# A change to a kernel

A Trainium2 kernel in raw Bass. Each change is traced through the code before it is run; then its result is given, and at the end why.

## The inputs

From the reference program:

~~~python
D_MODEL = 1024
BATCH = 1
SEQ = 512
DEPTH = 2
DEC_BATCH = 8
DEC_SEQ = 8
PAST_LEN = 2048
PAGE_SIZE = 128
D_MIX = D_MODEL
RET_HEADS = 4
RET_DK = D_MIX // 2 // RET_HEADS
RET_DV = RET_DK
RET_WIDTH = RET_HEADS * RET_DV
RET_CHUNK = 128
MLA_HEADS = 4
MLA_NOPE = 128
MLA_ROPE = 64
MLA_DV = (D_MIX - RET_WIDTH) // MLA_HEADS
MLA_WIDTH = MLA_HEADS * MLA_DV
Q_RANK = 384
KV_RANK = 256
MLA_SCALE = (MLA_NOPE + MLA_ROPE) ** -0.5
ATTN_BLOCK = 128
ROPE_BASE = 10000.0
EPS = 1e-6
GN_EPS = 1e-5
NEG_INF = -1e30
IN_COLS = 2 * RET_HEADS * RET_DK + 2 * RET_WIDTH + Q_RANK + KV_RANK + MLA_ROPE + MLA_WIDTH
kernel_name = "hymba_retention_mla_decode_step"
_drawn_inputs = setup_inputs
def setup_inputs(seed: int = 0) -> dict:
    key = jax.random.key(seed)
    ks = jax.random.split(key, 24)
    f32 = jnp.float32
    n_pages = PAST_LEN // PAGE_SIZE
    n_used = DEC_BATCH * n_pages
    n_pool = n_used + n_used // 4
    def nrm(k, shape, scale):
        return jax.random.normal(k, shape, f32) * scale
    def gain(k, n):
        return 1.0 + 0.02 * jax.random.normal(k, (DEPTH, n), f32)
    page_table = jax.random.permutation(ks[0], n_pool)[:n_used].reshape(DEC_BATCH, n_pages).astype(jnp.int32)
    return {
        "x_prompt": nrm(ks[1], (BATCH, SEQ, D_MODEL), 1.0),
        "x_sample": nrm(ks[2], (DEC_BATCH, DEC_SEQ, D_MODEL), 1.0),
        "cache_ckv": nrm(ks[3], (DEPTH, n_pool, PAGE_SIZE, KV_RANK), 1.0),
        "cache_kpe": nrm(ks[4], (DEPTH, n_pool, PAGE_SIZE, MLA_ROPE), 1.0),
        "state_ret": nrm(ks[5], (DEPTH, DEC_BATCH, RET_HEADS, RET_DK, RET_DV), 0.5),
        "page_table": page_table,
        "norm_w": gain(ks[6], D_MODEL),
        "w_in": nrm(ks[7], (DEPTH, D_MODEL, IN_COLS), D_MODEL ** -0.5),
        "q_a_norm_w": gain(ks[8], Q_RANK),
        "w_qb": nrm(ks[9], (DEPTH, Q_RANK, MLA_HEADS * (MLA_NOPE + MLA_ROPE)), Q_RANK ** -0.5),
        "qn_w": gain(ks[10], MLA_NOPE),
        "qp_w": gain(ks[11], MLA_ROPE),
        "kv_a_norm_w": gain(ks[12], KV_RANK),
        "kp_w": gain(ks[13], MLA_ROPE),
        "w_kb": nrm(ks[14], (DEPTH, KV_RANK, MLA_HEADS * MLA_NOPE), KV_RANK ** -0.5),
        "kn_w": gain(ks[15], MLA_NOPE),
        "w_vb": nrm(ks[16], (DEPTH, KV_RANK, MLA_HEADS * MLA_DV), KV_RANK ** -0.5),
        "ret_gn_w": gain(ks[17], RET_WIDTH),
        "w_out": nrm(ks[18], (DEPTH, D_MIX, D_MODEL), D_MIX ** -0.5),
    }
def setup_inputs(seed=0):
    import zlib
    import numpy as np
    out = dict(_drawn_inputs(seed))
    spreads = {}
    factors = {'cache_ckv': 2.788,
     'cache_kpe': 5.388,
     'q_a_norm_w': 8.0,
     'qn_w': 8.0,
     'qp_w': 8.0,
     'kv_a_norm_w': 2.865,
     'kp_w': 2.754,
     'kn_w': 8.0,
     'ret_gn_w': 4.887}
    for name, (base, spread) in spreads.items():
        noise = np.random.default_rng([zlib.crc32(name.encode()), seed]).standard_normal(out[name].shape)
        drawn = base * np.exp(spread * noise) if base else spread * noise
        out[name] = __import__('jax').numpy.asarray(drawn.astype(out[name].dtype))
    for name, factor in factors.items():
        out[name] = (out[name] * factor).astype(out[name].dtype)
    return out
~~~

## The kernel

This version passes the check below. Parts that the changes do not touch are left out, as marked.

~~~python
import numpy as np
import concourse.bass as bass
from concourse import mybir
from concourse.alu_op_type import AluOpType as ALU
FP32 = mybir.dt.float32
FP32R = mybir.dt.float32r
INT32 = mybir.dt.int32
ACT = mybir.ActivationFunctionType
AX = mybir.AxisListType
P = 128
DEPTH, D, SEQ = 2, 1024, 512
NB, NT = 8, 8
PAGE, NPAGE, POOL = 128, 16, 160
H, DK = 4, 128
ROPE, QR, KVR = 64, 384, 256
TILES = SEQ // P + 1
S_TILE = TILES - 1
ST = NB * NT
TOK = SEQ + ST
DC = D // P
KC = KVR // P
QC = QR // P
HW = H * DK
C_K, C_V, C_GR, C_QL = HW, 2 * HW, 3 * HW, 4 * HW
# ... lines 25 to 39 left out
HQ = H * NT
LOG_G = np.log1p(-np.exp2(-5.0 - np.arange(H, dtype=np.float32))).astype(np.float32)
def rows(t):
    return ST if t == S_TILE else P
def constants():
# ... lines 45 to 53 left out
    place = np.stack([p, p % NT], 1).astype(np.float64) + 1.0
# ... lines 55 to 61 left out
    s = np.arange(ST)
    same = s[:, None] // NT == s[None, :] // NT
    step_mask = np.zeros((P, ST))
    step_mask[:ST] = same & (s[:, None] <= s[None, :])
    new_mask = np.zeros((P, NB, H, NT))
    new_mask[:ST] = np.where(same & (s[:, None] <= s[None, :]), 0.0, NEG).reshape(ST, NB, 1, NT)
    own = np.zeros((P, NB))
    own[:ST] = s[:, None] // NT == np.arange(NB)[None, :]
# ... lines 70 to 73 left out
    at, place_of, cols = 0, {}, []
# ... lines 75 to 81 left out
def build(nc, x_prompt, x_sample, cache_ckv, cache_kpe, state_ret, page_table, norm_w, w_in, q_a_norm_w,
          w_qb, qn_w, qp_w, kv_a_norm_w, kp_w, w_kb, kn_w, w_vb, ret_gn_w, w_out, const,
          y_prompt, y_sample, ckv_p, kpe_p, ret_p, ckv_s, kpe_s, ret_s):
    base = [(nc.sbuf_base + 63) // 64 * 64]
    def place(name, shape, dt=FP32, at=base):
        n = 4 * int(np.prod(shape[1:]))
        tensor = nc.alloc_sbuf_tensor_at(name, shape, dt, offset=at[0])
        at[0] += (n + 31) // 32 * 32
        return tensor
    z = place("z", [P, TILES, COLS])
    cst = place("cst", [P, CONST.shape[1]])
    def const_view(name):
        a, n = PLACE[name]
        return cst[:, a:a + n]
    ident, ones, neg_half = const_view("ident"), const_view("ones"), const_view("neg_half")
    norm_b = place("norm_b", [P, D])
    gn_b = place("gn_b", [P, HW])
    qa_b = place("qa_b", [P, QR])
    kva_b = place("kva_b", [P, KVR])
    qp_b = place("qp_b", [P, ROPE])
    kp_b = place("kp_b", [P, ROPE])
    qk_w = place("qk_w", [P, 2])
    qkn_w = place("qkn_w", [P, 1])
    wqb = place("wqb", [P, QC, H * (DK + ROPE)])
    wkb = place("wkb", [P, KC, HW])
    wq_hi = place("wq_hi", [P, KC, HQ + HW + HQ], FP32R)
    wq_lo = place("wq_lo", [P, KC, HQ + HW + HQ], FP32R)
    wvb = place("wvb", [P, KC, HW])
    pages = place("pages", [1, NB * NPAGE], INT32)
    stat = place("stat", [P, 64])
    rstat = place("rstat", [P, 64])
    pool_tmp = place("pool_tmp", [P, 64])
    A0 = base[0]
    at = [A0]
    hT_hi = place("hT_hi", [P, DC, TOK], FP32R, at)
    hT_lo = place("hT_lo", [P, DC, TOK], FP32R, at)
    raw = place("raw", [P, 4, 2, GW], FP32, at)
    W_HI1 = at[0] + 4 * DC * GW
    w_hi = place("w_hi", [P, 2, DC, GW], FP32R, at)
    w_lo = place("w_lo", [P, 2, DC, GW], FP32R, at)
    assert at[0] <= nc.sbuf_usable_end, at[0]
    at = [A0]
    qt32 = place("qt32", [P, KC, NB, H, NT], FP32, at)
    qt_hi = place("qt_hi", [P, KC, NB, H, NT], FP32R, at)
    qt_lo = place("qt_lo", [P, KC, NB, H, NT], FP32R, at)
    qp_s = place("qp_s", [P, NB, 2, H, NT], FP32, at)
    s_new = place("s_new", [P, NB, H, NT], FP32, at)
    olat = place("olat", [P, KC, H, ST], FP32, at)
    c_new = place("c_new", [P, KVR], FP32, at)
    D0 = at[0]
# ... lines 132 to 139 stand in the diff
    kpe = place("kpe", [P, TILES, ROPE], FP32, at)
    kpe_t = place("kpe_t", [P, 2, TILES, ROPE], FP32, at)
    assert KPE_AT >= W_HI1 - 4 * DC * GW and at[0] <= W_HI1
    gate = place("gate", [P, 2, 2 * HW], FP32, at)
    qlT = place("qlT", [P, 2, QC, P], FP32, at)
    sq = place("sq", [P, 2, H, DK + ROPE], FP32, at)
    qn = place("qn", [P, H, DK], FP32, at)
    qp = place("qp", [P, 3, H, ROPE], FP32, at)
    kn = place("kn", [P, H, DK], FP32, at)
    wkbT = place("wkbT", [P, H, KVR], FP32, at)
    assert at[0] <= nc.sbuf_usable_end, at[0]
    at = [E0]
    t1 = place("t1", [P, 2 * H, 2, DK // 2], FP32, at)
    t2 = place("t2", [P, 2 * H, 2, DK // 2], FP32, at)
    qkT = place("qkT", [P, 2 * H, P], FP32, at)
    am = place("am", [P, H, P], FP32, at)
    S_AT = at[0]
    S = place("S", [P, H, DK], FP32, at)
    assert W_HI1 <= S_AT and at[0] <= W_HI1 + 4 * DC * (OG[1] - OG[0])
    ks = place("ks", [P, H, DK], FP32, at)
    vm = place("vm", [P, NB, DK], FP32, at)
    oT = nc.alloc_sbuf_tensor_at("oT", [P, H, ST], FP32, offset=at[0])
    on = place("on", [P, HW], FP32, at)
    bn = place("bn", [P, H, 6], FP32, at)
    mv = place("mv", [P, H, 2], FP32, at)
    assert at[0] <= nc.sbuf_usable_end, at[0]
    mx = place("mx", [P, 16, 4], FP32, at)
    pr = place("pr", [P, SEQ], FP32, at)
    prT = place("prT", [P, SEQ], FP32, at)
    END = nc.sbuf_usable_end // 64 * 64
    S0_AT = END - 4 * H * NB * DK
    QK_AT = S0_AT - 2 * 4 * 2 * HW
    assert at[0] <= QK_AT, (at[0], QK_AT)
    S0 = nc.alloc_sbuf_tensor_at("S0", [P, H, NB, DK], FP32, offset=S0_AT)
    qk = nc.alloc_sbuf_tensor_at("qk", [P, 2, 2 * H, DK], FP32, offset=QK_AT)
    at = [D0]
    KP_AT = S0_AT - 4 * NPAGE * ROPE
    assert KP_AT >= QK_AT + 4 * 2 * HW and NPAGE * KVR <= H * NB * DK
    ckv = [nc.alloc_sbuf_tensor_at("ckv0", [P, NPAGE, KVR], FP32, offset=S0_AT),
           place("ckv1", [P, NPAGE, KVR], FP32, at)]
    kp = [nc.alloc_sbuf_tensor_at("kp0", [P, NPAGE, ROPE], FP32, offset=KP_AT),
          place("kp1", [P, NPAGE, ROPE], FP32, at)]
    cT_hi = place("cT_hi", [P, 2, 2 * KC, P], FP32R, at)
    cT_lo = place("cT_lo", [P, 2, 2 * KC, P], FP32R, at)
    ksq = place("ksq", [P, 2, 2, HQ + HW], FP32, at)
    kss = place("kss", [P, 2, HALF, H], FP32, at)
    kss_t = place("kss_t", [P, 2, 2, H], FP32, at)
    krs = place("krs", [P, 2, HALF, H], FP32, at)
    nope = place("nope", [P, 2, NPAGE, HQ], FP32, at)
# ... lines 189 to 197 left out
    at[0] = max(at[0], W_HI1)
# ... lines 199 to 204 left out
    ps = nc.alloc_psum_tensor("ps", [P, 8, 512], FP32)
# ... lines 206 to 224 left out
    stage = sem("stage_done")
# ... lines 226 to 269 left out
    def stage_end(eng, k):
        eng.drain()
        eng.sem_inc(stage, 1)
        eng.wait_ge(stage, len(engines) * (k + 1))
    def layer_end(eng, name):
        eng.drain()
# ... lines 276 to 280 left out
    def zc(t, c0, n):
        return z[0:rows(t), t, c0:c0 + n]
    @block.sync
    def _(sp):
# ... lines 285 to 307 left out
        def load_x(t):
            src = x_sample.rearrange("b t d -> (b t) d") if t == S_TILE else x_prompt[0, t * P:(t + 1) * P, :]
            sp.dma_start(zc(t, 0, D), src).then_inc(x_in[t], 16)
# ... lines 311 to 324 left out
        with sp.Fori(0, DEPTH) as L:
# ... lines 326 to 341 left out
            sp.dma_start(ckv_s[bass.ds(L, 1), :, :, :].rearrange("l b t k -> (l b t) k"),
                           zc(S_TILE, C_C, KVR)).then_inc(out_done, 16)
            sp.dma_start(kpe_s[bass.ds(L, 1), :, :, :].rearrange("l b t k -> (l b t) k"),
                           kpe[0:ST, S_TILE, :]).then_inc(out_done, 16)
# ... lines 346 to 377 left out
            sp.dma_start(z[0:ST, S_TILE, 0:D], ys_t).then_inc(xold_in, 16)
# ... lines 379 to 401 left out
            for g in range(3):
# ... lines 403 to 405 left out
                sp.dma_start(ys_t[:, cols], z[0:ST, S_TILE, cols]).then_inc(x_out, 16)
# ... lines 407 to 425 left out
    def _(pe):
# ... lines 427 to 448 left out
        with pe.Fori(0, DEPTH) as L:
# ... lines 450 to 468 left out
            first_group(lambda t: turn_tile(t, lambda t, c: zc(t, H0 + c * P, P), x_normed, x_turned, x_lo),
# ... lines 470 to 482 left out
            def latents(t):
# ... lines 484 to 487 left out
                for c in range(QC):
                    pe.transpose(ps[:, 0, c * P:c * P + n], zc(t, C_QL + c * P, P), ident[0:n, 0:n])
                pe.transpose(ps[0:ROPE, 0, QC * P:QC * P + n], kpe[0:n, t, :], ident[0:n, 0:n])
                for c in range(KC):
                    m = pe.transpose(ps[:, 1, c * P:c * P + n], zc(t, C_C + c * P, P), ident[0:n, 0:n])
                m.then_inc(lat_turned, 1)
            def q_project(t):
# ... lines 495 to 498 left out
                for half in range(2):
                    w = 2 * (DK + ROPE)
                    for c in range(QC):
                        m = pe.matmul(ps[0:n, 2 + half, 0:w], qlT[:, t % 2, c, 0:n],
                                      wqb[:, c, half * w:(half + 1) * w], start=c == 0, stop=c == QC - 1)
# ... lines 504 to 509 left out
                    pe.wait_ge(k_ok, t)
                    pe.wait_ge(v_kept, t)
                for bank, w in ((6, wkb), (7, wvb)):
                    if bank == 7 and t == S_TILE:
                        continue
                    for c in range(KC):
                        m = pe.matmul(ps[0:n, bank, :], cT[:, c, t * P:t * P + n], w[:, c, :],
                                      start=c == 0, stop=c == KC - 1)
                m.then_inc(kv_ps, 1)
            def q_turn(t):
                n = rows(t)
                pe.wait_ge(q_ok, t + 1)
                if t >= 1:
                    pe.wait_ge(k_kept, t)
                    pe.wait_ge(qp_kept, t)
                for h in range(H):
                    pe.transpose(ps[:, 4, h * P:h * P + n], qn[0:n, h, :], ident[0:n, 0:n])
                for h in range(H):
                    m = pe.transpose(ps[0:ROPE, 5, h * P:h * P + n], qp[0:n, 0, h, :], ident[0:n, 0:n])
                m.then_inc(q_turned, 1)
            def k_turn(t):
                pe.wait_ge(k_ok, t + 1)
                pe.wait_ge(q_kept, t + 1)
                for h in range(H):
                    m = pe.transpose(ps[:, 4, h * P:(h + 1) * P], kn[:, h, :], ident)
                m.then_inc(k_turned, 1)
            latents(0)
            for t in range(TILES + 1):
                if t < TILES:
                    q_project(t)
                    kv_project(t)
                if t + 1 < TILES:
                    latents(t + 1)
                if t >= 1:
                    q_turn(t - 1)
                    if t - 1 < S_TILE:
                        k_turn(t - 1)
            pe.wait_ge(q_kept, TILES)
            pe.wait_ge(qp_kept, TILES)
            pe.wait_ge(lat_turned, TILES)
            pe.wait_ge(lat_kept, 3 * TILES)
            for c in range(KC):
                for h in range(H):
                    n = c * H + h
                    m = pe.matmul(ps[:, 0, n * ST:(n + 1) * ST], wkbT[:, h, c * P:(c + 1) * P],
                                  qnT[:, h, SEQ:TOK], start=True, stop=True)
            m.then_inc(absorb_ps, 1)
            pe.wait_ge(absorb_kept, 3)
            pe.wait_ge(q_ok, TILES)
# ... lines 559 to 565 stand in the diff
            def ret_turn(k):
                n = rows(mix_tile(k))
                pe.wait_ge(roped, k + 1)
                if k >= 1:
                    pe.wait_ge(r_kept, k)
                    pe.wait_ge(up_ok, k)
                for j in range(2 * H):
                    m = pe.transpose(ps[:, j // H, (j % H) * P:(j % H) * P + n], qk[0:n, k % 2, j, :],
                                     ident[0:n, 0:n])
                m.then_inc(r_turned, 1)
            def ret_scores(k):
                n = rows(mix_tile(k))
                pe.wait_ge(r_kept, k + 1)
                if k >= 1:
                    pe.wait_ge(a_ok, k)
                if k >= 2:
                    pe.wait_ge(s_ok, k - 1)
                for h in range(H):
                    m = pe.matmul(ps[0:n, 2, h * P:h * P + n], qkT[:, H + h, 0:n], qkT[:, h, 0:n],
                                  start=True, stop=True)
                m.then_inc(a_ps, 1)
            def step_read():
                pe.wait_ge(s0_in, 16 * H)
                for h in range(H):
                    for b in range(NB):
                        m = pe.matmul(ps[:, 0, h * ST + b * NT:h * ST + (b + 1) * NT], S0[:, h, b, :],
                                      qkT[:, h, b * NT:(b + 1) * NT], start=True, stop=True)
                m.then_inc(qs_ps, 1)
            def step_update(h):
                pe.wait_ge(vm_ok, h + 1)
                pe.wait_ge(ks_kept, 1)
                pe.wait_ge(qs_kept, 1)
                for half in range(2):
                    m = pe.matmul(ps[:, half, :], ks[0:ST, h, :],
                                  vm[0:ST, 4 * half:4 * half + 4, :].rearrange("p b e -> p (b e)"),
                                  start=True, stop=True)
                m.then_inc(up_ps, 1)
            def ret_out(k):
                t = mix_tile(k)
                n = rows(t)
                pe.wait_ge(a_ok, k + 1)
                if k == 0:
                    pe.wait_ge(qs_kept, 1)
                else:
                    pe.wait_ge(r_norm, k)
                if k >= 2:
# ... lines 612 to 618 stand in the diff
                        m = pe.matmul(o, qkT[:, h, 0:n], S[:, h, :], start=False, stop=True)
                m.then_inc(o_ps, 1)
                if k >= 1:
                    for h in range(H):
                        m = pe.matmul(ps[:, 2, h * DK:(h + 1) * DK], qk[0:n, k % 2, H + h, :],
                                      zc(t, C_V + h * DK, DK), start=True, stop=True)
                    m.then_inc(kvs_ps, 1)
            def scores(n):
                i, h = divmod(n, H)
                if n >= 2:
                    pe.wait_ge(p_ok, n - 1)
                keys = (i + 1) * P
                pe.matmul(ps[:, 4 + n % 2, 0:keys], qnT[:, h, i * P:(i + 1) * P], knT[:, h, 0:keys],
                          start=True, stop=False)
                pe.matmul(ps[:, 4 + n % 2, 0:keys], qpT[:, h, i * P:(i + 1) * P], kpeT[:, 0:keys],
                          start=False, stop=True).then_inc(sc_ps, 1)
            def turn_probs(n):
                i = n // H
                pe.wait_ge(p_ok, n + 1)
                if n >= 1:
                    pe.wait_ge(pT_kept, n)
                for j in range(i + 1):
                    m = pe.transpose(ps[:, 6, j * P:(j + 1) * P], pr[:, j * P:(j + 1) * P], ident)
                m.then_inc(pT_ps, 1)
            def attend(n):
                i, h = divmod(n, H)
                pe.wait_ge(pT_kept, n + 1)
                if n >= 1:
                    pe.wait_ge(po_ok, n)
                for j in range(i + 1):
                    m = pe.matmul(ps[:, 7, 0:DK], prT[:, j * P:(j + 1) * P],
                                  V[:, j, h * DK:(h + 1) * DK], start=j == 0, stop=j == i)
                m.then_inc(po_ps, 1)
            def attn_step(n):
                if n + 1 < NBLK:
                    scores(n + 1)
                if n < NBLK:
                    turn_probs(n)
                if n >= 1:
                    attend(n - 1)
            scores(0)
            for n in range(STEPS[0]):
                attn_step(n)
            ret_turn(0)
            for k in range(TILES):
                n0 = STEPS[k]
                ret_scores(k)
                if k == 0:
# ... lines 667 to 725 left out
            def tail_attend(s, b):
                pe.wait_ge(pr_ok, s + 1)
                for n in range(KT):
                    r = ST if n == NPAGE else P
# ... lines 730 to 778 left out
            for h in range(H):
                for c in range(KC):
                    m = pe.matmul(ps[0:ST, 0, h * DK:(h + 1) * DK], olat[:, c, h, :], wvb[:, c, h * DK:(h + 1) * DK],
# ... lines 782 to 797 left out
            first_group(lambda t: turn_tile(t, lambda t, c: zc(t, (C_GR if c < 4 else C_GA) + (c % 4) * P, P),
# ... lines 799 to 805 left out
    def _(act):
        def keep_hi(t, turned, kept, scale):
            n = rows(t)
            for half in range(2):
                u = 2 * t + half
                act.wait_ge(turned, u + 1)
                act.activation(hT_hi[:, 4 * half:4 * half + 4, t * P:t * P + n],
                               ps[:, 5 + u % 3, :].rearrange("p (c n) -> p c n", c=4)[:, :, 0:n],
                               ACT.Copy, scale=scale).then_inc(kept, 1)
        act.wait_ge(const_in, 16)
        act.wait_ge(cleared, 1)
        with act.Fori(0, DEPTH) as L:
            def square_x(t):
                act.wait_ge(x_in[t], 16)
                act.activation(zc(t, D, D), zc(t, 0, D), ACT.Square, accum_out=stat[0:rows(t), t:t + 1])
                act.drain()
                act.sem_inc(x_sq, 1)
            def split(g, par, first):
                for k in range(4):
                    if k == 0 and not first:
                        act.wait_ge(z_in_psum, (g - 1) * TILES)
                    act.wait_ge(raw_in[k], 16 * (g + 1))
                    act.activation(w_hi[:, par, 2 * k:2 * k + 2, :], raw[:, k, :, :], ACT.Copy).then_inc(w_hi_ok, 1)
            square_x(0)
            split(0, 0, True)
            square_x(1)
            square_x(2)
            for t in range(TILES):
                keep_hi(t, x_turned, x_hi, 1.0)
                if t + 3 < TILES:
                    square_x(t + 3)
            split(1, 1, True)
            with act.Fori(1, NG // 2) as i:
                split(i * 2, 0, False)
                split(i * 2 + 1, 1, False)
            for t in range(TILES):
                n = rows(t)
                act.wait_ge(z_kept, (NG - 2) * TILES + t + 1)
                for k, (c0, w) in enumerate(((C_QL, QR), (C_C, KVR), (C_KPE, ROPE))):
                    act.activation(ps[0:n, 5 + k, 0:w], zc(t, c0, w), ACT.Square,
                                   accum_out=stat[0:n, k * 8 + t:k * 8 + t + 1]).then_inc(lat_sq, 1)
                act.drain()
            stage_end(act, 0)
            act.wait_ge(wsmall_in, 16 * SMALL)
            act.wait_ge(wkbT_ps, 1)
            act.activation(wkbT[:, :, :].rearrange("p h (c k) -> p (h c k)", c=KC),
                           ps[:, 6:8, :].rearrange("p b n -> p (b n)"), ACT.Copy).then_inc(wkbT_kept, 1)
            act.activation(wq_hi[:, :, HQ:HQ + HW], wkb[:, :, :], ACT.Copy).then_inc(wkb_hi_ok, 1)
            def gates(t):
                n = rows(t)
                if t >= 2:
                    act.wait_ge(gate_ok, t - 1)
                for k, c0 in enumerate((C_GR, C_GA)):
                    m = act.activation(gate[0:n, t % 2, k * HW:(k + 1) * HW], zc(t, c0, HW), ACT.Tanh, scale=0.5)
                m.then_inc(gate_tanh, 1)
            act.wait_ge(qkn_ok, 1)
            def keep_latents(t):
                n = rows(t)
                act.wait_ge(lat_turned, t + 1)
                if t >= 2:
                    act.wait_ge(q_ps, t - 1)
# ... lines 867 to 873 stand in the diff
                               ACT.Copy).then_inc(lat_kept, 1)
            def post_a(t):
                n = rows(t)
                act.wait_ge(q_ps, t + 1)
                if t >= 1:
                    act.wait_ge(k_ss, t)
                act.activation(sq[0:n, :, :, :].rearrange("p a h k -> p (a h k)")[:, 0:768].rearrange("p (b n) -> p b n", b=2),
                               ps[0:n, 2:4, 0:384], ACT.Square).then_inc(q_sq, 1)
                act.wait_ge(kv_ps, t + 1)
                act.activation(sq[0:n, 1, 0:4, 0:DK], ps[0:n, 6, :].rearrange("p (h k) -> p h k", h=H), ACT.Square)\
                    .then_inc(k_sq, 1)
                if t < S_TILE:
                    act.activation(V[:, t, :], ps[:, 7, :], ACT.Copy).then_inc(v_kept, 1)
            def post_b(t):
                n = rows(t)
                act.wait_ge(q_turned, t + 1)
# ... lines 890 to 896 stand in the diff
                    for half in range(2):
                        m = act.activation(qp_s[half * ROPE:(half + 1) * ROPE, :, half, :, :].rearrange("p b h q -> p h b q"),
                                       ps[0:ROPE, 5, :].rearrange("p (h n) -> p h n", h=H)[:, :, 0:n]
                                       .rearrange("p h (b q) -> p h b q", b=NB), ACT.Copy)
                    m.then_inc(qp_kept, 1)
                else:
                    act.drain()
                    act.sem_inc(qp_kept, 1)
                    act.wait_ge(k_turned, t + 1)
                    act.activation(knT[:, :, t * P:(t + 1) * P],
                                   ps[:, 4, :].rearrange("p (h n) -> p h n", h=H), ACT.Copy).then_inc(k_kept, 1)
            keep_latents(0)
            for t in range(TILES + 1):
                if t < TILES:
                    post_a(t)
                if t + 1 < TILES:
                    keep_latents(t + 1)
                if t >= 1:
                    post_b(t - 1)
                if t < TILES:
                    gates(t)
            act.wait_ge(absorb_ps, 1)
            for c in range(KC):
                act.activation(qt32[:, c, :, :, :].rearrange("p b h q -> p h b q"),
                               ps[:, 0, c * H * ST:(c + 1) * H * ST].rearrange("p (h b q) -> p h b q", h=H, b=NB),
                               ACT.Copy).then_inc(absorb_kept, 1)
            act.drain()
            act.activation(qt_hi[:, :, :, :, :].rearrange("p c b h q -> p (c b h q)"),
                           qt32[:, :, :, :, :].rearrange("p c b h q -> p (c b h q)"), ACT.Copy)\
                .then_inc(absorb_kept, 1)
            stage_end(act, 1)
            def ret_keep(k):
                n = rows(mix_tile(k))
                act.wait_ge(r_turned, k + 1)
                if k >= 1:
                    act.wait_ge(o_ps, k)
                act.activation(qkT[:, :, 0:n], ps[:, 0:2, :].rearrange("p b (h n) -> p (b h) n", h=H)[:, :, 0:n],
                               ACT.Copy).then_inc(r_kept, 1)
            def step_scale(h):
                act.wait_ge(up_ok, h + 1)
                act.activation(S0[:, h, :, :], S0[:, h, :, :], ACT.Copy, scale=float(np.exp(NT * np.float64(LOG_G[h]))))\
                    .then_inc(up_scaled, 1)
            def attn_step(n):
                if n == NBLK:
                    return
                i = n // H
                act.wait_ge(sc_max, n + 1)
                if n >= 1:
# ... lines 945 to 950 left out
                act.activation(prT[:, 0:(i + 1) * P], ps[:, 6, 0:(i + 1) * P], ACT.Copy).then_inc(pT_kept, 1)
# ... lines 952 to 955 left out
            act.activation(ks[0:ST, :, :], qk[0:ST, 0, H:2 * H, :], ACT.Copy).then_inc(ks_kept, 1)
            act.wait_ge(qs_ps, 1)
            act.activation(oT[:, :, :].rearrange("p h n -> p (h n)"), ps[:, 0, 0:H * ST], ACT.Copy).then_inc(qs_kept, 1)
# ... lines 959 to 970 left out
            def keep_pair(n, q, first):
# ... lines 972 to 975 left out
                act.activation(cT_hi[:, par, :, :].rearrange("p a n -> p (a n)"), ps[:, 0, :], ACT.Copy)\
                    .then_inc(c_hi_ok, 1)
                act.wait_ge(kp_turned, n + 1)
                act.activation(kpT[:, par, :], ps[:, 5, 0:P], ACT.Copy).then_inc(kpT_ok, 1)
            def square_pair(n, seq, b, q, first):
# ... lines 981 to 983 left out
                for j in range(2):
# ... lines 985 to 988 left out
                    act.activation(nope[:, b, 2 * q + j, :], src, ACT.Copy).then_inc(kk_kept, 1)
                act.wait_ge(rp_ps, n + 1)
                act.activation(rot[:, b, 2 * q:2 * q + 2, :].rearrange("p n c -> p (n c)"), ps[:, 6, 0:2 * HQ],
                               ACT.Copy).then_inc(rp_kept, 1)
# ... lines 993 to 1013 left out
            def split_out(g):
# ... lines 1015 to 1017 left out
                for k in range(4):
# ... lines 1019 to 1024 left out
                    act.activation(w_hi[:, g % 2, 2 * k:2 * k + 2, 0:n],
                                   raw[:, k, :, 0:n] if g else wout0[:, k, :, :], ACT.Copy).then_inc(w_hi_ok, 1)
# ... lines 1027 to 1033 left out
    def _(dve):
# ... lines 1035 to 1044 left out
        dve.memset(z[ST:P, S_TILE, :], 0.0)
        dve.memset(stat[:, :], 0.0)
        dve.drain()
        dve.sem_inc(cleared, 2)
        dve.wait_ge(const_in, 16)
        with dve.Fori(0, DEPTH) as L:
            dve.wait_ge(norm_in, 16)
            def norm(t):
                n = rows(t)
                dve.wait_ge(x_rs, t + 1)
                dve.scalar_tensor_tensor(out=zc(t, H0, D), in0=zc(t, 0, D), scalar=rstat[0:n, t:t + 1],
# ... lines 1056 to 1084 left out
            def latents(t):
                n = rows(t)
                dve.wait_ge(lat_rs, t + 1)
                for c0, w, col, gain in ((C_KPE, ROPE, 16, kp_b), (C_QL, QR, 0, qa_b), (C_C, KVR, 8, kva_b)):
                    dve.scalar_tensor_tensor(out=zc(t, c0, w), in0=zc(t, c0, w), scalar=rstat[0:n, col + t:col + t + 1],
                                             in1=gain[0:n, :], op0=ALU.mult, op1=ALU.mult)
                dve.drain()
                kz = zc(t, C_KPE, ROPE).rearrange("p (a k) -> p a k", a=2)
# ... lines 1093 to 1096 left out
                dve.drain()
                dve.tensor_tensor(kpe[0:n, t, 0:half], kpe_t[0:n, 0, t, 0:half], kpe_t[0:n, 1, t, half:ROPE], ALU.subtract)
                dve.tensor_tensor(kpe[0:n, t, half:ROPE], kpe_t[0:n, 0, t, half:ROPE], kpe_t[0:n, 1, t, 0:half], ALU.add)
                dve.drain()
# ... lines 1101 to 1107 left out
            def post_q(t):
# ... lines 1109 to 1113 left out
                dve.drain()
# ... lines 1115 to 1128 left out
                dve.drain()
# ... lines 1130 to 1132 left out
                dve.drain()
# ... lines 1134 to 1138 left out
                dve.drain()
                dve.tensor_tensor(qp[0:n, 0, :, 0:half], qp[0:n, 1, :, 0:half], qp[0:n, 2, :, half:ROPE], ALU.subtract)
                dve.tensor_tensor(qp[0:n, 0, :, half:ROPE], qp[0:n, 1, :, half:ROPE], qp[0:n, 2, :, 0:half], ALU.add)
                dve.drain()
# ... lines 1143 to 1151 left out
            def gates(t):
                n = rows(t)
                dve.wait_ge(gate_tanh, t + 1)
                for k, c0 in enumerate((C_GR, C_GA)):
                    dve.scalar_tensor_tensor(out=zc(t, c0, HW), in0=gate[0:n, t % 2, k * HW:(k + 1) * HW],
                                             scalar=1.0, in1=zc(t, c0, HW), op0=ALU.add, op1=ALU.mult)
                dve.drain()
                dve.tensor_tensor(zc(t, C_GR, HW), zc(t, C_GR, HW), gn_b[0:n, :], ALU.mult).then_inc(gate_ok, 1)
# ... lines 1160 to 1162 left out
            dve.tensor_copy(c_new[0:ST, :], zc(S_TILE, C_C, KVR))
# ... lines 1164 to 1171 left out
            sn = s_new[0:ST, :, :, :].rearrange("p b h q -> p (b h q)")
            for b in range(NB):
                dve.tensor_tensor(s_new[0:ST, b, :, :],
                                  ps[0:ST, 2, b * HQ:(b + 1) * HQ].rearrange("p (h q) -> p h q", h=H),
                                  rstat[0:ST, 32:36].rearrange("p (h o) -> p h o", o=1).to_broadcast((ST, H, NT)),
                                  ALU.mult)
            dve.drain()
            dve.tensor_tensor(sn, ps[0:ST, 3, 0:NB * HQ], sn, ALU.add)
            dve.drain()
            dve.tensor_tensor(sn, sn, const_view("new_mask")[0:ST, :], ALU.add)
            stage_end(dve, 1)
            def rope_qk(k):
# ... lines 1184 to 1195 left out
                dve.drain()
# ... lines 1197 to 1199 left out
            def ret_mask(k):
# ... lines 1201 to 1205 left out
                dve.tensor_tensor(am[0:n, :, 0:n],
# ... lines 1207 to 1209 left out
            def ret_state(k):
# ... lines 1211 to 1214 left out
                dve.drain()
                for h in range(H):
                    dve.bn_aggr(mv[0:n, h, :], bn[0:n, h, :])
                dve.drain()
                dve.sem_inc(r_mean, 1)
                if k >= 1:
                    dve.wait_ge(kvs_ps, k)
                    kv = ps[:, 2, :].rearrange("p (h k) -> p h k", h=H)
                    dec = const_view("chunk_decay").rearrange("p (h o) -> p h o", o=1).to_broadcast((P, H, DK))
                    if k == 1:
                        dve.tensor_tensor(S[:, :, :], kv, dec, ALU.mult).then_inc(s_ok, 1)
                    else:
                        dve.tensor_tensor(S[:, :, :], kv, S[:, :, :], ALU.add)
                        dve.drain()
                        dve.tensor_tensor(S[:, :, :], S[:, :, :], dec, ALU.mult).then_inc(s_ok, 1)
            def ret_norm(k):
                n = rows(mix_tile(k))
                dve.wait_ge(r_rs, k + 1)
                if k >= 1:
                    dve.wait_ge(y_ret, k)
                for h in range(H):
                    m = dve.tensor_scalar(on[0:n, h * DK:(h + 1) * DK], ps[0:n, 3, h * DK:(h + 1) * DK],
                                          mv[0:n, h, 0:1], rstat[0:n, 40 + h:41 + h], ALU.subtract, ALU.mult)
                m.then_inc(r_norm, 1)
            def step_add(h):
                dve.wait_ge(up_ps, h + 1)
                dve.tensor_tensor(S0[:, h, :, :].rearrange("p b e -> p (b e)"),
                                  ps[:, 0:2, :].rearrange("p b n -> p (b n)"),
                                  S0[:, h, :, :].rearrange("p b e -> p (b e)"), ALU.add).then_inc(up_ok, 1)
            def attn_max(n):
                i = n // H
                dve.wait_ge(sc_ps, n + 1)
                diag = ps[:, 4 + n % 2, i * P:(i + 1) * P]
                dve.tensor_tensor(diag, diag, const_view("future"), ALU.add)
                dve.drain()
                dve.tensor_reduce(mx[:, n, 0:1], ps[:, 4 + n % 2, 0:(i + 1) * P], AX.X, ALU.max)
                dve.drain()
                dve.tensor_scalar(mx[:, n, 1:2], mx[:, n, 0:1], -SCALE, None, ALU.mult).then_inc(sc_max, 1)
            def attn_out(n):
                i, h = divmod(n, H)
                dve.wait_ge(po_ps, n + 1)
                dve.reciprocal(mx[:, n, 3:4], mx[:, n, 2:3])
                dve.drain()
                y = z[:, i, C_GA + h * DK:C_GA + (h + 1) * DK]
                dve.scalar_tensor_tensor(out=y, in0=ps[:, 7, 0:DK], scalar=mx[:, n, 3:4], in1=y,
                                         op0=ALU.mult, op1=ALU.mult).then_inc(po_ok, 1)
            def attn_step(n):
                if n + 1 < NBLK:
# ... lines 1263 to 1268 stand in the diff
                attn_step(n)
            for k in range(TILES):
                n0 = STEPS[k]
                ret_mask(k)
                attn_step(n0)
                if k + 1 < TILES:
                    rope_qk(k + 1)
                ret_state(k)
                attn_step(n0 + 1)
                if k < H:
                    step_add(k)
                attn_step(n0 + 2)
                ret_norm(k)
                for n in range(n0 + 3, STEPS[k + 1]):
                    attn_step(n)
            stage_end(dve, 2)
            for b in range(2):
                dve.memset(Ssc[ST:P, b, NPAGE, :], NEG)
            def keep_pair(n, q, first):
                par = q % 2
                dve.wait_ge(c_hi_ok, n + 1)
                dve.tensor_tensor(cT_lo[:, par, :, :].rearrange("p a n -> p (a n)"), ps[:, 0, :],
                                  cT_hi[:, par, :, :].rearrange("p a n -> p (a n)").bitcast(FP32),
                                  ALU.subtract).then_inc(c_lo_ok, 1)
            def beside_w(seq, b):
                c0 = b * (HQ + HW)
                for dst, src in ((wq_hi, qt_hi), (wq_lo, qt_lo)):
                    m = dve.tensor_copy(dst[:, :, c0:c0 + HQ],
                                        src[:, :, bass.ds(seq, 1), :, :].rearrange("p c b h q -> p c (b h q)")
                                        .bitcast(FP32))
                m.then_inc(qs_ok, 1)
            def sum_pair(n, b, q):
                dve.wait_ge(kk_sq, n * 2 + 2)
                hs, k = divmod(q, PAIRS // 2)
                c0 = HQ * (1 - b)
                dve.tensor_reduce(kss[:, hs, 2 * k:2 * k + 2, :],
                                  ksq[:, q % 2, :, c0:c0 + HW].rearrange("p j (h k) -> p j h k", h=H),
                                  AX.X, ALU.add).then_inc(kk_ss, 1)
            def half_scores(s, b, hs):
                dve.wait_ge(rp_kept, s * PAIRS + (hs + 1) * (PAIRS // 2))
                dve.wait_ge(kk_rs, s * PAIRS + (hs + 1) * (PAIRS // 2))
                half = slice(hs * HALF, (hs + 1) * HALF)
                dve.tensor_tensor(Tn[:, :, :].rearrange("p n (h q) -> p n h q", h=H),
                                  nope[:, b, half, :].rearrange("p n (h q) -> p n h q", h=H),
                                  krs[:, hs, :, :].rearrange("p n (h o) -> p n h o", o=1).to_broadcast((P, HALF, H, NT)),
                                  ALU.mult)
                dve.drain()
                dve.tensor_tensor(Ssc[:, b, half, :], rot[:, b, half, :], Tn[:, :, :], ALU.add).then_inc(ds_ok, 1)
                dve.drain()
            def tail_max(s, b):
                src = s_new[0:ST, bass.ds(s, 1), :, :].rearrange("p b h q -> p (b h q)")
                dve.tensor_copy(Ssc[0:ST, b, NPAGE, :], src)
                dve.drain()
                dve.tensor_reduce(m1[:, :], Ssc[:, b, :, :].rearrange("p n c -> p c n"), AX.X, ALU.max)\
                    .then_inc(m1_ok, 1)
            def tail_diag(s):
                dve.wait_ge(m1_turned, s + 1)
                dve.tensor_reduce(m2[:, :], ps[0:HQ, 7, 0:P], AX.X, ALU.max)
                dve.drain()
# ... lines 1328 to 1337 left out
            def tail_divide(s):
                dve.wait_ge(den_ps, s + 1)
                dve.reciprocal(rden[:, :], ps[0:HQ, 7, P + HQ + KVR:P + HQ + KVR + 1])
                dve.drain()
# ... lines 1342 to 1389 left out
            dve.tensor_tensor(zc(S_TILE, C_GA, HW), ps[0:ST, 0, :], zc(S_TILE, C_GA, HW), ALU.mult)
            dve.drain()
            dve.sem_inc(y_ready, TILES)
            stage_end(dve, 3)
            def split_out(g):
                n = OG[g + 1] - OG[g]
                for k in range(4):
                    dve.wait_ge(w_hi_ok, 4 * (NG + g) + k + 1)
                    dve.tensor_tensor(w_lo[:, g % 2, 2 * k:2 * k + 2, 0:n],
                                      raw[:, k, :, 0:n] if g else wout0[:, k, :, :],
                                      w_hi[:, g % 2, 2 * k:2 * k + 2, 0:n].bitcast(FP32), ALU.subtract)\
                        .then_inc(w_lo_ok, 1)
            split_out(0)
            for t in range(TILES):
                keep_lo(t, y_turned, y_hi, y_lo, 0.5)
            split_out(1)
            dve.wait_ge(xold_in, 32)
            for g in range(3):
                if g == 1:
                    split_out(2)
                n_cols = OG[g + 1] - OG[g]
                for t in range(TILES):
                    n = rows(t)
                    dve.wait_ge(out_ps, TILES * g + t + 1)
                    x = zc(t, OG[g], n_cols)
                    dve.tensor_tensor(x, ps[0:n, t, 0:n_cols], x, ALU.add).then_inc(x_new, 1)
            layer_end(dve, "vector")
    @block.gpsimd
    def _(pool):
        def inv_root(dst, src, tmp, n, mean, eps, done, rows_=P):
            pool.tensor_scalar(tmp, src, mean, eps, ALU.mult, ALU.add)
            pool.drain()
            nh = neg_half[0:rows_, 0:1]
            shape = dst.shape
            if len(shape) == 3:
                nh = nh.rearrange("p (a b) -> p a b", a=1)
            m = pool.tensor_tensor(dst, tmp, nh.to_broadcast(tuple(shape)), ALU.pow)
            if done is not None:
                m.then_inc(done, 1)
        pool.wait_ge(const_in, 16)
        pool.wait_ge(cleared, 1)
        with pool.Fori(0, DEPTH) as L:
            for t in range(TILES):
                pool.wait_ge(x_sq, t + 1)
                inv_root(rstat[:, t:t + 1], stat[:, t:t + 1], pool_tmp[:, t:t + 1], 1, 1.0 / D, EPS, x_rs)
            for t in range(TILES):
                pool.wait_ge(lat_sq, 3 * (t + 1))
                for k, w in enumerate((QR, KVR, ROPE)):
                    c = slice(8 * k + t, 8 * k + t + 1)
                    inv_root(rstat[:, c], stat[:, c], pool_tmp[:, c], 1, 1.0 / w, EPS, None)
                pool.drain()
# ... lines 1441 to 1446 stand in the diff
                inv_root(rstat[0:n, 24:28], stat[0:n, 24:28], pool_tmp[0:n, 24:28], 4, 1.0 / DK, EPS, None, n)
                inv_root(rstat[0:n, 28:32], stat[0:n, 28:32], pool_tmp[0:n, 28:32], 4, 1.0 / ROPE, EPS, q_rs, n)
                pool.wait_ge(k_ss, t + 1)
                if t >= 1:
                    pool.wait_ge(k_ok, t)
                inv_root(rstat[0:n, 32:36], stat[0:n, 32:36], pool_tmp[0:n, 32:36], 4, 1.0 / DK, EPS, k_rs, n)
            pool.wait_ge(out_done, 16 * 4)
            stage_end(pool, 1)
            def rope_sin(k):
                t = mix_tile(k)
                n = rows(t)
                if k >= 1:
                    pool.wait_ge(rope_mix, k)
                src = z[0:n, t, 0:2 * HW].rearrange("p (a k) -> p a k", k=DK // 2)
                tab = const_view("sin_r")[0:n, t * 64:(t + 1) * 64].rearrange("p (o k) -> p o k", o=1)
                pool.tensor_tensor(t2[0:n, :, :, :].rearrange("p h a k -> p (h a) k"), src,
                                   tab.to_broadcast((n, 4 * H, DK // 2)), ALU.mult).then_inc(rope2, 1)
            def decay_qk(k):
                n = rows(mix_tile(k))
                pool.wait_ge(rope_mix, k + 1)
                kind = 1 if k == 0 else 0
                dec = const_view("decay")[0:n, kind * 2 * H:(kind + 1) * 2 * H].rearrange("p (h o) -> p h o", o=1)
                pool.tensor_tensor(qk[0:n, k % 2, :, :], qk[0:n, k % 2, :, :], dec.to_broadcast((n, 2 * H, DK)),
                                   ALU.mult).then_inc(roped, 1)
            def ret_root(k):
                n = rows(mix_tile(k))
                pool.wait_ge(r_mean, k + 1)
                if k >= 1:
                    pool.wait_ge(r_norm, k)
                inv_root(rstat[0:n, 40:44], mv[0:n, :, 1], pool_tmp[0:n, 40:44], 4, 1.0, GN_EPS, r_rs, n)
            def ret_y(k):
                t = mix_tile(k)
                pool.wait_ge(r_norm, k + 1)
                pool.tensor_tensor(zc(t, C_GR, HW), zc(t, C_GR, HW), on[0:rows(t), :], ALU.mult).then_inc(y_ret, 1)
            def step_mask(h):
                if h >= 1:
                    pool.wait_ge(up_ps, h)
                v = zc(S_TILE, C_V + h * DK, DK).rearrange("p (o k) -> p o k", o=1)
                own = const_view("own")[0:ST, :].rearrange("p (b o) -> p b o", o=1)
                pool.tensor_tensor(vm[0:ST, :, :], v.to_broadcast((ST, NB, DK)),
                                   own.to_broadcast((ST, NB, DK)), ALU.mult).then_inc(vm_ok, 1)
            rope_sin(0)
            decay_qk(0)
            step_mask(0)
            for k in range(TILES):
                if k + 1 < TILES:
                    rope_sin(k + 1)
                    decay_qk(k + 1)
                ret_root(k)
# ... lines 1496 to 1503 left out
            def pair_norms(n, s, q, first):
# ... lines 1505 to 1509 left out
                pool.drain()
                pool.tensor_tensor(tmp, tmp, spread_col(key_mean[:, 1:2]), ALU.add)
                pool.drain()
# ... lines 1513 to 1528 left out
_OUTS = [(1, SEQ, D), (NB, NT, D), (DEPTH, 1, SEQ, KVR), (DEPTH, 1, SEQ, ROPE), (DEPTH, 1, H, DK, DK),
# ... lines 1530 to 1544 left out
~~~

## The check

Each version is built for the chip and then run in the instruction-level simulator with its race detector on. The run must end, and the outputs must be finite and agree with the reference within bounds. A version can fail by a data race, a semaphore race, a deadlock, NaN or inf, wrong values, a read of memory that it has not written, or a refusal by the build. The simulator fills memory that was never written with NaN and refuses most reads of bytes that still belong to an earlier tile.

## Change 1, to the kernel above

~~~diff
--- before.py
+++ after.py
@@ -132,8 +132,8 @@
     V = place("V", [P, TILES - 1, HW], FP32, at)
     knT = place("knT", [P, H, SEQ], FP32, at)
     qnT = place("qnT", [P, H, TOK], FP32, at)
-    qpT = place("qpT", [ROPE, H, TOK], FP32, at)
-    kpeT = place("kpeT", [ROPE, TOK], FP32, at)
+    qpT = place("qpT", [P, H, TOK], FP32, at)
+    kpeT = place("kpeT", [P, TOK], FP32, at)
     E0 = at[0]
     cT = place("cT", [P, KC, TOK], FP32, at)
     KPE_AT = at[0]
@@ -559,7 +559,7 @@
             for c in range(KC):
                 pe.matmul(ps[0:ST, 2, 0:NB * HQ], cT[:, c, SEQ:TOK],
                           qt32[:, c, :, :, :].rearrange("p b h q -> p (b h q)"), start=c == 0, stop=c == KC - 1)
-            pe.matmul(ps[0:ST, 3, 0:NB * HQ], kpeT[:, SEQ:TOK],
+            pe.matmul(ps[0:ST, 3, 0:NB * HQ], kpeT[0:ROPE, SEQ:TOK],
                       qp_s[0:ROPE, :, 0, :, :].rearrange("p b h q -> p b (h q)"), start=True, stop=True)\
                 .then_inc(snew_ps, 1)
             stage_end(pe, 1)
@@ -612,7 +612,7 @@
                     pe.wait_ge(s_ok, k - 1)
                 for h in range(H):
                     o = ps[0:n, 3, h * DK:(h + 1) * DK]
-                    m = pe.matmul(o, am[0:n, h, 0:n], zc(t, C_V + h * DK, DK), start=True, stop=k == 1)
+                    m = pe.matmul(o, am[:, h, 0:n], z[:, t, C_V + h * DK:C_V + (h + 1) * DK], start=True, stop=k == 1)
                     if k == 0:
                         m = pe.matmul(o, oT[:, h, :], ident, start=False, stop=True)
                     elif k >= 2:
@@ -867,7 +867,7 @@
                 act.activation(qlT[:, t % 2, :, 0:n],
                                ps[:, 0, 0:QC * P].rearrange("p (c n) -> p c n", c=QC)[:, :, 0:n],
                                ACT.Copy).then_inc(lat_kept, 1)
-                act.activation(kpeT[:, t * P:t * P + n], ps[0:ROPE, 0, QC * P:QC * P + n], ACT.Copy)\
+                act.activation(kpeT[0:ROPE, t * P:t * P + n], ps[0:ROPE, 0, QC * P:QC * P + n], ACT.Copy)\
                     .then_inc(lat_kept, 1)
                 act.activation(cT[:, :, t * P:t * P + n],
                                ps[:, 1, 0:KC * P].rearrange("p (c n) -> p c n", c=KC)[:, :, 0:n],
@@ -890,7 +890,7 @@
                 act.activation(qnT[:, :, t * P:t * P + n],
                                ps[:, 4, :].rearrange("p (h n) -> p h n", h=H)[:, :, 0:n],
                                ACT.Copy, scale=qkn_w[:, 0:1]).then_inc(q_kept, 1)
-                act.activation(qpT[:, :, t * P:t * P + n],
+                act.activation(qpT[0:ROPE, :, t * P:t * P + n],
                                ps[0:ROPE, 5, :].rearrange("p (h n) -> p h n", h=H)[:, :, 0:n],
                                ACT.Copy)
                 if t == S_TILE:
@@ -1263,6 +1263,7 @@
                     attn_max(n + 1)
                 if n >= 1:
                     attn_out(n - 1)
+            dve.memset(am[ST:P, :, 0:ST], 0.0)
             attn_max(0)
             rope_qk(0)
             for n in range(STEPS[0]):
@@ -1441,6 +1442,8 @@
                 pool.sem_inc(lat_rs, 1)
             stage_end(pool, 0)
             pool.memset(qp_s[:, :, :, :, :], 0.0)
+            pool.memset(qpT[ROPE:P, :, :], 0.0)
+            pool.memset(kpeT[ROPE:P, :], 0.0)
             for t in range(TILES):
                 n = rows(t)
                 pool.wait_ge(q_ss, t + 1)
~~~

### Trace

1. Hunks in order.
- Hunk 1: `qpT` and `kpeT` grow from 64 to 128 partitions, in the stage-1 SBUF area.
- Hunk 2: the `snew_ps` matmul into bank 3 now slices `kpeT[0:ROPE, SEQ:TOK]`.
- Hunk 3: the first matmul of `ret_out` (bank 3) reads `am[:, h, 0:n]` and `z[:, t, C_V+h*DK : ...]`, 128 partitions instead of n.
- Hunks 4 and 5: ScalarE writes `kpeT[0:ROPE, ...]` and `qpT[0:ROPE, ...]`.
- Hunk 6: VectorE `memset(am[ST:P, :, 0:ST], 0.0)` at the start of stage 2, with no semaphore.
- Hunk 7: GpSimd memsets `qpT[64:128]` and `kpeT[64:128]` after `stage_end(pool, 0)`.
- Not in the diff but altered: `scores` reads `qpT[:, h, ...]` and `kpeT[:, 0:keys]`, now with K = 128.

2. Do addresses move? `place` computes `n = 4 * int(np.prod(shape[1:]))`, which leaves out dim 0. `qpT` stays 4·4·576 = 9216 bytes and `kpeT` 2304 bytes per partition. `E0`, `KPE_AT`, `S_AT` and every assert keep their values.

3. Shapes and legality. Hunk 2 contracts `kpeT[0:64]` with `qp_s[0:ROPE]`: K = 64 on both sides. Hunks 4 and 5 copy 64 PSUM partitions to 64 SBUF partitions. In `scores` both operands have 128 partitions. In `ret_out`, `am[:, h, 0:n]` is [128, n], the moving operand [128, 128], the output `ps[0:n, 3, ...]` [n, 128]. All three memsets target SBUF, fp32, starting at partition 64; no GpSimd operand touches PSUM. Each operand is legal.

4. Hunk 7: does anything still use those bytes when GpSimd clears them? The area from `A0` held `hT_hi`, `hT_lo`, `raw`, `w_hi` in stage 0. `stage_end` does `eng.drain()`, `sem_inc(stage, 1)`, `wait_ge(stage, len(engines) * (k + 1))`, so every engine in `engines` has drained stage 0 before GpSimd passes it. The second layer passes the same barrier.

5. Who else touches `qpT` and `kpeT` in stage 1? ScalarE writes partitions 0–63, GpSimd 64–127: disjoint. TensorE's stage-1 read is `kpeT[0:ROPE, SEQ:TOK]`, the lower half only. The neighbouring GpSimd instructions are the `qp_s` memset and `inv_root` on `rstat`, `stat`, `pool_tmp`, all other bytes. The first read of the upper halves is `scores(0)`, after `stage_end(pe, 1)`, which includes the drain in `stage_end(pool, 1)`. That barrier orders the write before the read.

6. Values in `scores`. For n = 0 (keys 128), n = 7 (i = 1, keys 256) and n = 15 (keys 512), rows 64–127 contribute 0·0. Both tensors lie below `E0`; the stage-2 tensors `t1`, `t2`, `qkT`, `am` start at `E0`, so the zeros survive through stage 2. The sums are unchanged.

7. Hunk 3 by trip. `ret_out` treats `k == 0` with `oT` and `qs_kept`, and `decay_qk` uses `kind = 1 if k == 0`, so trip 0 is the sample tile, t = 4, n = 64. `mix_tile` itself is left out. For k = 1, 2 and 4, n = 128: `am[:, h, 0:128]` and `z[:, t, ...]` equal the former slices exactly. Only k = 0 reads new bytes: `am[64:128, h, 0:64]` and `z[64:128, 4, 1024+128h : 1152+128h]`.

8. Who writes `z[64:128, 4, :]`? `dve.memset(z[ST:P, S_TILE, :], 0.0)`, then `dve.drain()` and `sem_inc(cleared, 2)`, before the layer loop; the stage barriers lie between it and TensorE's read. The printed writers of tile 4 use `zc` (rows 0–63), `z[0:ST, S_TILE, ...]`, or `attn_out` with i = 0..3. The rows stay zero in both layers, so no NaN enters from this operand.

9. Hunk 6, write after earlier use. `am` starts at `E0` + 4096 + 4096 + 4096 = `E0` + 12288. In stage 1: `cT` takes 4608 bytes, `kpe` 1280, `kpe_t` 2560, so `gate` begins at `E0` + 8448 and runs 8192 bytes; `am` (12288–14336) overlays `gate`. The memset follows `stage_end(dve, 1)`, after every use of `gate`. In layer 2 the earlier `am` readers are several barriers back, so the zeros are renewed each layer.

10. Is the memset ordered before TensorE's read at k = 0? TensorE does `pe.wait_ge(a_ok, k + 1)`. `a_ok` counts `ret_mask`; its increment line is left out, but `ret_scores` and `ret_out` wait on it around the `am[0:n, :, 0:n]` write. The memset has no increment of its own. The next call is `attn_max(0)`: after its `tensor_tensor` comes `dve.drain()`. The Trainium skill, "PSUM — Partial Sum Buffer", states that a drain waits until the engine is fully idle, while a mere sequencer instruction does not. So the memset has completed at that drain, `ret_mask(0)` is issued later, and `a_ok` reaches 1 only afterwards. The chain is memset, drain, `a_ok` = 1, matmul.

11. Same-engine overwrite of the cleared bytes. `ret_mask(0)` writes `am[0:64, :, 0:64]`, disjoint from partitions 64–127. `ret_mask(1)` writes `am[0:128, :, 0:128]`, over the memset region; the drains in `attn_max(0)` and `rope_qk` lie between, so the two writes are ordered.

12. Write after read: can `ret_mask(1)` overwrite `am[64:128]` while `ret_out(0)` still reads it? The waits of `ret_mask` are left out, so the printed chain is used. On VectorE `ret_norm(0)` precedes `ret_mask(1)`. `ret_norm(0)` waits `r_rs` ≥ 1, and reads bank 3, the result of `ret_out(0)`. `r_rs` comes from `ret_root(0)`, which waits `r_mean` ≥ 1, raised in `ret_state(0)` after statistics of that same result; that function's wait is left out. `o_ps` is attached to the last matmul of the h loop, and the Trainium skill, "TensorE: Matmul & The Clock Gate", states that matmuls start and end in program order, so `o_ps` = 1 covers all four `am` reads, every partition included. Whatever guards rows 0–63 of that matmul guards rows 64–127, since they are one instruction.

13. Values at k = 0: rows 64–127 give 0·0, and the flags `start=True, stop=k == 1` and the following `oT` accumulation into `o` are untouched. Bank 3 receives the same sums.

14. Semaphores. No increment or wait was added or removed, so counts and cycles stand as before. The memsets wait on nothing.

15. Weighing. No fault was found: addresses are fixed (2), the padded halves are written under their own names behind barriers (4, 5, 8, 9), and padded products are zero (6, 13). The riskiest new access is TensorE's read of `am[64:128, h, 0:64]` in `ret_out(0)`, whose writer carries no semaphore; the first `dve.drain()` in `attn_max(0)`, followed by `pe.wait_ge(a_ok, k + 1)`, closes it. The remaining doubt lies in the lines left out of `ret_mask` and `ret_state`. The version is expected to pass.

Verdict before the run: it passes the check (chance of passing: 88 in 100).

### Result

The version failed with a data race.

~~~text
RaceCondition: Serialization hazard (Pool instruction with Q7 core 4 writing SBUF partitions 64-79 then Pool instruction with Q7 core 0 writing SBUF partitions 64-79): the earlier instruction is Pool instruction #46 and engine Pool is only synchronized with Pool instructions through #45 when the current instruction issues; two Q7 cores both reading, or both writing, the same 16 SBUF partitions at the same time can corrupt data and hang the Pool engine (seen on trn2 hardware). Make the Pool engine wait for the earlier instruction's completion before it issues the current one.
Earlier instruction:
I-7708 :  PL Memset wait:S[stage_done]>=4 out=[dt.float32@qp_s_76_set:[[512, 128], [1, 512]]] mode=Const constant=0 
Current instruction:
I-7709 :  PL Memset out=[dt.float32@qpT_83_set+147456:[[2304, 64], [1, 2304]]] mode=Const constant=0 
~~~

## Trying a fix

The message pairs Pool instruction #46, the full memset of `qp_s`, with the next one, `pool.memset(qpT[ROPE:P, :, :], 0.0)`. Q7 cores are counted from the operand's start partition: the first memset starts at 0, so core 4 writes 64-79; the second starts at 64, so core 0 writes them. Disjoint tensors, which step 5 relies on, do not help. Pool is synchronized only through #45; nothing completes #46 first. The change set this off by adding memsets at `ROPE`. The repair needs completion at each change of start partition. The two new memsets agree with each other, but the `inv_root` calls return to partition 0: core 4 writes `pool_tmp` at 64-79, perhaps beside core 0's `kpeT` write, and `q_ss` counts no memset. Hence a drain on each side.

~~~diff
--- before.py
+++ after.py
@@ -1443,6 +1443,8 @@
             stage_end(pool, 0)
             pool.memset(qp_s[:, :, :, :, :], 0.0)
+            pool.drain()
             pool.memset(qpT[ROPE:P, :, :], 0.0)
             pool.memset(kpeT[ROPE:P, :], 0.0)
+            pool.drain()
             for t in range(TILES):
                 n = rows(t)
~~~

The first drain completes the `qp_s` memset before core 0 starts at partition 64; the second completes both new memsets before `inv_root` starts at partition 0. Drains change no semaphore count, address or value and wait on no other engine, so no deadlock arises. The remaining risk is a second fault hidden by the first, chiefly the wider `am` read in `ret_out`, which rests on left-out lines of `ret_mask`. That risk looks small. Chance of passing: 88 in 100.

The patched version passed the check.

The run confirms that completion between the `qp_s` memset and the `qpT` memset removes the reported race, and that nothing behind it fails the check; the patched version was not run on a chip. The patch cures the fault and keeps the whole change. It gives up the overlap between Pool instructions at the two drains. The second drain, after the `kpeT` memset, was not tested alone, so its need is not proven.

## Why change 1 failed

The rule comes from the message: two Q7 cores must not both read, or both write, the same 16 SBUF partitions at once, even in different tensors. The Trainium skill, "GPSIMD Engine Reference", states that consecutive Pool instructions are no barrier between cores. Before the change every printed Pool compute instruction whose start is shown began at partition 0, so each core kept to the same partitions in all of them. The message reports corruption and hangs on trn2 hardware.

The trace in hindsight. Step 5 went wrong: "The neighbouring GpSimd instructions are the `qp_s` memset and `inv_root` on `rstat`, `stat`, `pool_tmp`, all other bytes." It assumed that disjoint bytes make consecutive Pool instructions safe and did not compare their partition ranges. The eight Q7 cores advance independently, so the question was which core serves partitions 64-79 in each instruction. Step 3 noted "starting at partition 64" and used it for legality only. Step 14, "The memsets wait on nothing", recorded the missing order and treated it as harmless. Step 15 therefore ranked the `am` read as riskiest; those lines stand unchanged in the patched version, which passed. The byte counts in steps 2 and 9 (9216, 2304, 8448, 12288) recount correctly.

To carry over. When a change adds a GpSimd instruction whose operand starts at a different partition than its neighbours on that engine, compare partition ranges, not only bytes. Where two different Q7 cores would both read, or both write, the same 16 partitions, look for a drain or completion wait between the two instructions.
